# A change to a kernel

A Trainium2 kernel in raw Bass. Each change is traced through the code before it is run; then its result is given, and at the end why.

## The inputs

From the reference program:

~~~python
D_MODEL = 1024
BATCH = 1
SEQ = 256
DEPTH = 2
CHUNK = 64
Q_BLOCK = 128
EPS = 1e-6
N_A_LAYERS = DEPTH // 2
N_B_LAYERS = DEPTH - N_A_LAYERS
A_HEADS = 6
A_HEAD_DIM = 128
A_WIDTH = A_HEADS * A_HEAD_DIM
CONV_K = 4
B_HEADS = 6
QK_NOPE = 128
QK_ROPE = 64
V_HEAD = 128
Q_LORA = 256
KV_LORA = 256
B_WIDTH = B_HEADS * V_HEAD
ROPE_THETA = 10000.0
N_MEM = 256
MEM_HEADS = 4
MEM_HEAD_DIM = 64
MEM_WIDTH = MEM_HEADS * MEM_HEAD_DIM
D_FF = 2816
MIX_WIDTH = A_WIDTH + MEM_WIDTH
A_IN = 4 * A_WIDTH + 2 * A_HEADS + MEM_WIDTH
B_IN = Q_LORA + MEM_WIDTH
DEPTH_2 = 1
SSM_EXPAND = 2
SSM_D_INNER = SSM_EXPAND * D_MODEL
SSM_HEAD_DIM = 64
SSM_HEADS = SSM_D_INNER // SSM_HEAD_DIM
SSM_GROUPS = 8
SSM_HEADS_PER_GROUP = SSM_HEADS // SSM_GROUPS
SSM_STATE = 128
SSM_CONV = 4
SSM_CHUNK = 128
SSM_CONV_DIM = SSM_D_INNER + 2 * SSM_GROUPS * SSM_STATE
ATT_HEADS = 8
ATT_HEAD_DIM = 128
ATT_WIDTH = ATT_HEADS * ATT_HEAD_DIM
MOBA_BLOCK = 256
MOBA_TOPK = 3
N_BRANCHES = 2
LN_EPS = 1e-5
def setup_inputs(seed=0):
    out = dict(first_inputs(seed))
    for name, value in second_inputs(seed + 1).items():
        if name != "x":
            out[name + "_2"] = value
    for name, value in third_inputs(seed + 2).items():
        if name != "x":
            out[name + "_3"] = value
    return out
def setup_inputs(seed=0):
    import zlib
    import numpy as np
    out = dict(_drawn_inputs(seed))
    spreads = {}
    factors = {'mem_norm': 7.171,
     'b_q_norm': 6.995,
     'kv_in_norm': 4.39,
     'kv_lat_norm': 4.418,
     'ffn_norm_3': 6.903,
     'mix_norm_3': 22.776,
     'b_scale_3': 3.243}
    for name, (base, spread) in spreads.items():
        noise = np.random.default_rng([zlib.crc32(name.encode()), seed]).standard_normal(out[name].shape)
        drawn = base * np.exp(spread * noise) if base else spread * noise
        out[name] = __import__('jax').numpy.asarray(drawn.astype(out[name].dtype))
    for name, factor in factors.items():
        out[name] = (out[name] * factor).astype(out[name].dtype)
    return out
~~~

## The kernel

This version passes the check below. Parts that the changes do not touch are left out, as marked.

~~~python
from contextlib import ExitStack, contextmanager
import numpy as np
import concourse.bass as bass
from concourse import mybir
F32 = mybir.dt.float32
F32R = mybir.dt.float32r
I32 = mybir.dt.int32
ALU = mybir.AluOpType
ACT = mybir.ActivationFunctionType
AX_X = mybir.AxisListType.X
P = 128
D = 1024
T = 256
NT = T // P
DC = D // P
# ... lines 16 to 20 left out
LEAD = 3
# ... lines 22 to 30 left out
GRP = 8
HPG = 4
SH = GRP * HPG
SP_ = 64
AH = 8
# ... lines 36 to 77 left out
    def up(self, by=1):
        self.sent += by
        return self.sem, by
# ... lines 81 to 84 left out
        self.block = None
        self.wl = self.sb("weights_lo", [P, SLOTS, SLOT], F32R)
        self.raw = nc.alloc_sbuf_tensor_at("weights_raw", [P, SLOTS, SLOT], F32, offset=nc.sbuf_base - SLOTS * SLOT * 4)
        self.wh = self.sb("weights_hi", [P, SLOTS, SLOT], F32R)
# ... lines 89 to 91 left out
        self.hi = self.sb("input_hi", [P, DC, T], F32R)
        self.lo = self.sb("input_lo", [P, DC, T], F32R)
        self.acc = ctx.enter_context(nc.psum_tensor("acc", [P, 4, 512], F32))
        self.work = ctx.enter_context(nc.psum_tensor("work", [P, 4, 512], F32))
        self.root, self.rstd = self.sb("root", [P, 2 * NT]), self.sb("inverse_root", [P, T + NT])
        self.half = self.sb("half_inverse_root", [P, NT])
# ... lines 98 to 100 left out
        self.rounded = ctx.enter_context(nc.semaphore("weights_rounded"))
        self.split = ctx.enter_context(nc.semaphore("weights_split"))
        self.used = ctx.enter_context(nc.semaphore("weights_used"))
# ... lines 104 to 106 left out
        self.turned, self.fed_hi, self.fed = (self.lasting("input_" + s) for s in ("turned", "rounded", "split"))
        self.squared, self.rooted, self.inverse, self.spread, self.summed, self.ready = (
            self.lasting("input_" + s) for s in ("squared", "rooted", "inverse", "diagonal", "row_summed", "row_ready"))
        self.halved = self.lasting("input_inverse_halved")
        self.normed, self.rows_loaded, self.centred, self.scaled = (
            self.lasting(s) for s in ("residual_normed", "gain_rows_loaded", "residual_centred", "residual_scaled"))
        self.items, self.landing = [], []
        self.issued = self.n_rounded = self.n_split = 0
        self.taken = 0
# ... lines 116 to 122 left out
    def c(self, name):
        a, b = CONSTS[name]
        return self.const[:, a:b]
# ... lines 126 to 134 left out
    def stage(self, items=0, join=False):
        first = self.taken
        self.taken += items
        if not join:
            self.close()
        if self.block is None:
            self.block = ExitStack()
            self.open = self.block.enter_context(self.nc.Block())
        yield self.open, first
        for s in self.semaphores.values():
            s.base, s.sent = s.base + s.sent, 0
# ... lines 146 to 155 left out
        _, kc, cols, _ = self.items[n]
        return self.raw[:, n % SLOTS, 0:kc * cols]
    def item(self, n):
        _, kc, cols, _ = self.items[n]
# ... lines 160 to 171 left out
    def round_weights(self, act, upto):
        upto = min(upto, self.taken + LEAD)
        while self.n_rounded < min(len(self.items), upto):
            n = self.n_rounded
            _, kc, cols, gain = self.items[n]
            raw, hi = self.raw_item(n), self.item(n)[0]
            act.wait_ge(self.landed[n % SLOTS].sem, self.landing[n])
            if gain is None:
                last = self.nc.scalar.activation(self.wh[:, n % SLOTS, 0:kc * cols], raw, ACT.Copy)
            else:
                g = self.g[gain[0]]
                for k in range(kc):
                    last = self.nc.scalar.activation(hi[:, k, :], raw[:, k * cols:(k + 1) * cols], ACT.Copy,
                                                     scale=g[:, gain[1] + k:gain[1] + k + 1])
            last.then_inc(self.rounded, 1)
            self.n_rounded += 1
    def split_weights(self, dve, upto):
        upto = min(upto, self.taken + LEAD)
        while self.n_split < min(len(self.items), upto):
            n = self.n_split
            _, kc, cols, gain = self.items[n]
            raw, hi, lo = self.raw_item(n), self.item(n)[0], self.item(n)[1]
            dve.wait_ge(self.rounded, n + 1)
            if gain is None:
                last = self.nc.vector.tensor_tensor(self.wl[:, n % SLOTS, 0:kc * cols], raw,
                                                    self.wh[:, n % SLOTS, 0:kc * cols].bitcast(F32), ALU.subtract)
            else:
                g = self.g[gain[0]]
                for k in range(kc):
                    last = self.nc.vector.scalar_tensor_tensor(
                        out=lo[:, k, :], in0=raw[:, k * cols:(k + 1) * cols], scalar=g[:, gain[1] + k:gain[1] + k + 1],
                        in1=hi[:, k, :].bitcast(F32), op0=ALU.mult, op1=ALU.subtract)
            last.then_inc(self.split, 1)
            self.n_split += 1
    def arrived(self, pe, n):
        pe.wait_ge(self.split, n + 1)
    def project(self, pe, n, out, pair, before=None):
        wh, wl = self.item(n)
        hi, lo = pair
        kc, cols = wh.shape[1], wh.shape[2]
        self.arrived(pe, n)
        parts = (cols + P - 1) // P
        if before is None:
            order = [(m, k) for m in range(parts) for k in range(kc)]
        else:
            order = [(m, k) for k0 in range(0, kc, 4) for m in range(parts) for k in range(k0, min(k0 + 4, kc))]
        for m, k in order:
            c = min(P, cols - m * P)
            o, ms = out[0:c, m * T:(m + 1) * T], slice(m * P, m * P + c)
            if m == 0 and before is not None:
                before(k)
            clear = k == 0 and (m % 2 == 0 or before is None)
            self.nc.tensor.matmul(o, wh[:, k, ms], hi[:, k, :], start=clear, stop=False, skip_group_check=True)
            self.nc.tensor.matmul(o, wh[:, k, ms], lo[:, k, :], start=False, stop=False, skip_group_check=True)
            last = self.nc.tensor.matmul(o, wl[:, k, ms], hi[:, k, :], start=False, stop=(k == kc - 1), skip_group_check=True)
        last.then_inc(self.used, 1)
    def accumulate(self, pe, n, pair, first, last_item):
        wh, wl = self.item(n)
        hi, lo = pair
# ... lines 231 to 245 left out
        wh, wl = self.item(n)
        hi, lo = pair
# ... lines 248 to 258 left out
        wh, wl = self.item(n)
        hi, lo = pair
# ... lines 261 to 272 left out
        wh, wl = self.item(n)
        hi, lo = pair
        t, half = q
        kc, ts, cols = wh.shape[1], slice(t * P, (t + 1) * P), slice(half * 512, (half + 1) * 512)
# ... lines 277 to 306 left out
        t, half = q
# ... lines 308 to 319 left out
class Feed:
    def __init__(self, K, src, order, gain=None, norm=False, row=False):
        self.K, self.src, self.order, self.gain, self.norm, self.row = K, src, order, gain, norm, row
        self.turns_left = 4
    def begin(self, ready, late=False):
        K = self.K
        self.late = late
        self.ready = ready
        self.n, K.feeds = K.feeds, K.feeds + 1
# ... lines 329 to 335 left out
    def turn(self, pe, i):
        K = self.K
        t, half = self.order[i]
        pe.wait_ge(*self.ready(i))
        if i >= 2:
            pe.wait_ge(*K.fed(4 * self.n + i - 1))
        for c in range(4):
            at = half * 512 + c * P
            last = K.nc.tensor.transpose(self.bank(i)[:, c * P:(c + 1) * P], self.src[:, t, at:at + P], K.c("ident"))
        last.then_inc(*K.turned.up())
        self.turns_left -= 1
    def round_quarter(self, act, i):
        K, nc = self.K, self.K.nc
        t, half = self.order[i]
        act.wait_ge(*K.turned(4 * self.n + i + 1))
        ts = slice(t * P, (t + 1) * P)
# ... lines 352 to 361 left out
        K, nc = self.K, self.K.nc
        t, half = self.order[i]
        dve.wait_ge(*K.fed_hi(4 * self.n + i + 1))
        ts = slice(t * P, (t + 1) * P)
# ... lines 366 to 376 left out
        K, nc = self.K, self.K.nc
# ... lines 378 to 388 left out
        K, nc = self.K, self.K.nc
# ... lines 390 to 395 left out
            nc.vector.tensor_tensor(K.diag[:, :, :], K.c("ident").unsqueeze(1).to_broadcast([P, NT, P]),
                                    self.rcol.unsqueeze(2).to_broadcast([P, NT, P]), ALU.mult).then_inc(*K.spread.up())
# ... lines 398 to 403 left out
        K = self.K
# ... lines 405 to 408 left out
        K = self.K
# ... lines 410 to 415 left out
    def await_part(self, pe, t, half):
        pe.wait_ge(*self.K.fed(4 * self.n + self.order.index((t, half)) + 1))
    def before_chunk(self, pe, k):
        if k == 0:
            while self.turns_left > (0 if self.late else 1):
                self.turn(pe, 4 - self.turns_left)
        if k == 2 and self.turns_left:
            self.turn(pe, 3)
        if k in (0, 4):
            for t in range(NT):
                self.await_part(pe, t, k // 4)
# ... lines 427 to 433 left out
        self.K, self.feed, self.order = K, feed, feed.order
    def begin(self):
        K = self.K
# ... lines 437 to 444 left out
        K, feed = self.K, self.feed
# ... lines 446 to 453 left out
        K, feed = self.K, self.feed
# ... lines 455 to 465 left out
class NormTail:
    early = False
    order = BY_TOKENS
    def __init__(self, K, feed, gain, bias=None):
        self.K, self.feed, self.rows = K, feed, [v for v in (gain, bias) if v is not None]
# ... lines 471 to 474 left out
        K = self.K
# ... lines 476 to 481 left out
        K = self.K
# ... lines 483 to 487 left out
    def scalar_part(self, act):
        K, nc, feed = self.K, self.K.nc, self.feed
# ... lines 490 to 498 left out
        K.round_weights(act, K.taken + 3)
        if feed:
            feed.square_rows(act)
# ... lines 502 to 507 stand in the diff
                K.add_quarter(dve, 2 * t + half, (t, half), self.quarter_at, last_item, alpha, scale_of)
                dve.wait_ge(*K.added(self.at + 2 * t + half + 1))
                nc.vector.bn_stats(K.stats[:, t, 6 * half:6 * half + 6], xt[:, halves[half]]).then_inc(*self.step.up())
# ... lines 511 to 528 left out
            for half in range(2):
                if self.shifted:
                    dve.wait_ge(*K.centred(self.centred_at + 2 * t + half + 1))
                nc.vector.scalar_tensor_tensor(out=xt[:, halves[half]], in0=xt[:, halves[half]], scalar=rstd,
                                               in1=self.rowbuf[:, 1 if self.shifted else 0, halves[half]], op0=ALU.mult,
                                               op1=ALU.add if self.shifted else ALU.mult).then_inc(*K.normed.up())
# ... lines 535 to 541 stand in the diff
class Input:
    def __init__(self, K, src, chunks=DC, pair=None):
        self.K, self.src, self.chunks = K, src, chunks
        self.hi, self.lo = pair or (K.hi, K.lo)
        self.before = 0
        self.rounded, self.split = K.count_of("source_rounded"), K.count_of("source_split")
# ... lines 548 to 561 left out
    def before_chunk(self, pe, k):
        pe.wait_ge(*self.split(k + 1))
# ... lines 564 to 579 left out
def plan_columns(K, w, c0, n, gain=None):
    for c in range(c0, c0 + n, FSTEP):
        K.columns(w, c, min(FSTEP, c0 + n - c), w.shape[0] // P, gain)
def load_inputs(K):
    nc, A = K.nc, K.A
    rows = K.ctx2.enter_context(K.fresh("vector_rows", [P, 4, P], F32))
    cleared, turned, copied = (K.count_of(s) for s in ("rows_cleared", "transposed", "copied"))
    first_constants, vectors_loaded = K.count_of("identity_loaded"), K.count_of("vectors_loaded")
    K.arrays_loaded = [K.lasting(f"{name}_loaded") for name in ("mem", "x")]
# ... lines 589 to 597 left out
    K.g, pieces, at = {}, [], 0
    for names, v in groups:
# ... lines 600 to 602 left out
        done = 0
# ... lines 604 to 635 left out
                last = nc.tensor.transpose(K.acc[:, 0, tile * P:(tile + 1) * P], rows[:, tile, :], K.c("ident"))
# ... lines 637 to 674 left out
def rms_norm(K, src, dst, gain, chunks=DC, squares=None):
    nc = K.nc
    squared, summed, rooted, inverse, normed = (K.count_of("norm_" + s) for s in
# ... lines 678 to 705 left out
def ffn(K, feed, tail, alpha=1.0, join=True):
    nc, norm = K.nc, feed.norm
    gated, gscaled, silued, hidden, hrounded, hsplit = (K.count_of(s) for s in (
        "gate_ready", "gate_scaled", "gate_silued", "hidden_ready", "hidden_rounded", "hidden_split"))
# ... lines 710 to 821 left out
def project_out(K, src, chunks, tail, alpha=1.0, inp=None):
    nc, passed = K.nc, inp
    inp = inp or Input(K, src, chunks=chunks)
    items = chunks // 2
    with ExitStack() as e, K.stage(items, join=passed is not None) as (block, n0):
# ... lines 827 to 870 left out
def project_features(K, src, chunks, dst, pair=None):
# ... lines 872 to 910 left out
    with K.stage(join=True) as (block, _):
# ... lines 912 to 917 left out
def project_jobs(K, jobs, inp=None, norm=False, scale=None, chunks_of=None, gated=None):
    nc = K.nc
    passed, scaled, multiplied = (K.count_of("projection_" + s) for s in ("passed_on", "scaled", "multiplied"))
    with ExitStack() as e:
        tmp = e.enter_context(K.fresh("projection", [P, 2, 2, T], F32)) if norm else None
        with K.stage(len(jobs), join=isinstance(inp, Feed)) as (block, n0):
# ... lines 924 to 991 left out
def project_tokens(K, dst_of, sizes, norm=False, func=ACT.Copy):
    nc = K.nc
    passed = K.count_of("projection_passed_on")
# ... lines 995 to 1026 left out
def project_conv(K, dst, taps, inp, norm=False, bias=None):
    nc = K.nc
    zeroed, raw, tap, silued = (K.count_of("conv_" + s) for s in ("zeroed", "raw_ready", "tap_added", "silued"))
# ... lines 1030 to 1033 left out
        with K.stage(items, join=isinstance(inp, Feed)) as (block, n0):
# ... lines 1035 to 1101 left out
def attend(K, heads, terms, v_of, out_of, scale, mask=None, width=P):
    nc = K.nc
    scored, scaled, maxed, negated, exped, inverse, normed, turned, turned_copied, mixed, copied = (
        K.count_of("attention_" + s) for s in ("scored", "scaled", "maxed", "negated", "exped", "inverse",
                                             "normed", "turned", "turned_copied", "mixed", "copied"))
# ... lines 1107 to 1708 left out
def latent_keys(K, x_in):
    nc = K.nc
    with ExitStack() as e:
# ... lines 1712 to 1721 left out
        passed = K.count_of("projection_passed_on")
        with K.stage(NH // 2) as (block, n0):
# ... lines 1724 to 1727 left out
            def _(pe):
                inp.before_chunk(pe, 1)
                for i in range(NH // 2):
                    wh, wl = K.item(n0 + i)
# ... lines 1732 to 1741 left out
                    for t in range(NT):
                        for j in range(2):
                            for k in range(2):
                                o, ts = K.work[:, vb, t * T + j * P:t * T + (j + 1) * P], slice(t * P, (t + 1) * P)
# ... lines 1746 to 1768 left out
def latent_mixer(K, x_in):
    nc = K.nc
    with ExitStack() as e:
# ... lines 1772 to 1777 left out
        inp, projected = Input(K, cq, chunks=2), K.count_of("head_projected")
        W = P + ROPE
        passed = K.count_of("projection_passed_on")
        with K.stage(2) as (block, n0):
# ... lines 1782 to 1785 left out
            def _(pe):
                inp.before_chunk(pe, 1)
                for hh in range(NH):
                    wh, wl = K.item(n0 + hh // 3)
# ... lines 1790 to 1829 left out
def hybrid_attention(K, feed, dtT):
    nc, bg = K.nc, K.g["b_gate"]
    with ExitStack() as e:
        sb = lambda name, shape, dt=F32: e.enter_context(K.fresh(name, shape, dt))
        q, k, v = sb("q_att", [P, AH, T]), sb("k_att", [P, AH, T]), sb("v_att", [P, NT, D])
        gate = sb("att_gates", [P, DC, T])
# ... lines 1836 to 1863 stand in the diff
                        last = nc.tensor.matmul(K.work[:, 2 + h % 2, t * T:(t + 1) * T], q[:, h, t * P:(t + 1) * P], k[:, h, :],
                                                start=True, stop=True)
                    last.then_inc(*scored.up())
                def turn(h):
                    pe.wait_ge(*normed(2 * h + 2))
                    if h >= 2:
                        pe.wait_ge(*taken(h - 1))
                    for t in range(NT):
                        for kt in range(NT):
                            last = nc.tensor.transpose(K.acc[:, 2 + h % 2, kt * T + t * P:kt * T + (t + 1) * P],
                                                       p_[:, h % 2, t, kt * P:(kt + 1) * P], K.c("ident"))
                    last.then_inc(*turned.up())
                def mix(h):
                    pe.wait_ge(*taken(h + 1))
                    if h >= 2:
                        pe.wait_ge(*split(h - 1))
                    for kt in range(NT):
# ... lines 1881 to 1894 stand in the diff
                        pe.wait_ge(*passed(9 + g if g < 2 else 11 + g))
                    K.project_part(pe, GI + g, K.work[:, g % 2, :], (K.hi, K.lo), m)
                    if hs == 0:
# ... lines 1898 to 1914 left out
            def _(act):
# ... lines 1916 to 1918 left out
                def copy_turned(h):
                    act.wait_ge(*turned(h + 1))
                    if h >= 2:
                        act.wait_ge(*mixed(h - 1))
# ... lines 1923 to 1940 stand in the diff
                    for t in range(NT):
                        nc.scalar.activation(p_[:, hs % 2, t, :], s_[:, hs % 2, t, :], ACT.Exp, bias=st[:, hs % 2, 1, t:t + 1],
                                             accum_out=st[:, hs % 2, 2, t:t + 1]).then_inc(*exped.up())
                    if m == 1:
                        act.wait_ge(K.used, GI + g + 1)
                        nc.scalar.activation(gate[:, 2 * g:2 * g + 2, :], work(g % 2), ACT.Copy).then_inc(*passed.up())
                    if hs >= 1:
# ... lines 1948 to 1954 stand in the diff
                round_head(AH - 2)
                round_head(AH - 1)
                K.round_weights(act, OI + 1 + LEAD)
                for c in range(DC):
                    act.wait_ge(*passed(13 + c // 2))
                    nc.scalar.activation(gate[:, c, :], gate[:, c, :], ACT.Sigmoid, bias=bg[:, DC + c:DC + c + 1])\
                        .then_inc(*opened.up())
                for i in range(1, 4):
                    K.round_weights(act, OI + i + 1 + LEAD)
            @block.vector
# ... lines 1965 to 1976 stand in the diff
                        nc.vector.scalar_tensor_tensor(out=s_[:, b, :, :].rearrange("p t k -> p (t k)"), in0=K.work[:, 2 + b, :],
                                                       scalar=P ** -0.5, in1=K.c("causalmask"), op0=ALU.mult, op1=ALU.add)\
                            .then_inc(*scaled.up())
                        dve.wait_ge(*scaled(hs + 1))
# ... lines 1981 to 1983 left out
                    if 1 <= hs <= AH:
                        b = (hs - 1) % 2
                        dve.wait_ge(*exped(2 * hs))
                        nc.vector.reciprocal(st[:, b, 3, :], st[:, b, 2, :]).then_inc(*inverse.up())
                        dve.wait_ge(*inverse(hs))
# ... lines 1989 to 1996 stand in the diff
                        nc.vector.tensor_tensor(al[:, h, :], K.acc[:, h % 2, 0:T], ah[:, h, :].bitcast(F32), ALU.subtract)\
                            .then_inc(*split.up())
# ... lines 1999 to 2007 left out
def hybrid_conv(K, xbc, xdt, btok, dtT, dt, dt2, rowv, dskip, before):
# ... lines 2009 to 2011 left out
    da, acum, last_, edec, z, e_, u_, l_ = (dt2[:, i, :] for i in range(8))
    dtf = dt[:, :, :].rearrange("p t h -> p (t h)")
# ... lines 2014 to 2019 stand in the diff
        with K.stage(ITEMS, join=True) as (block, n0):
            @block.sync
            def _(sp):
                sp.wait_ge(*before)
                for i, row in enumerate((A["a_log_2"], A["dt_bias_2"])):
                    sp.dma_start(rowv[:, i, :], row.rearrange("(a h) -> a h", a=1).to_broadcast([P, SH])).then_inc(*loaded.up(16))
                with nc.allow_non_contiguous_dma(reason="one word per pair of heads"):
                    for j in range(2):
                        sp.dma_start(dskip[64 * j:64 * j + 64, :],
                                     A["d_skip_2"].rearrange("(a c j) -> a c j", a=1, j=2)[:, :, j].to_broadcast([64, 16]))\
                            .then_inc(*loaded.up(16))
# ... lines 2031 to 2050 stand in the diff
                        pe.wait_ge(*raw(i - 3))
                    K.project(pe, n0 + i, K.work[:, i % 4, :], (K.hi, K.lo))
                    if i == 0:
                        pe.wait_ge(*before)
                        for t in range(NT):
# ... lines 2056 to 2077 stand in the diff
                    act.wait_ge(K.used, n0 + i + 1)
# ... lines 2079 to 2085 stand in the diff
                        act.wait_ge(*tap(6 * (i - 1)))
                    nc.scalar.activation(pad[:, i % 2, :, 3:], K.work[:, i % 4, :].rearrange("p (m t) -> p m t", m=2), ACT.Copy)\
# ... lines 2088 to 2091 left out
                    if i == 2:
                        act.wait_ge(*loaded(64))
                        nc.scalar.activation(rowv[:, 0, :], rowv[:, 0, :], ACT.Exp).then_inc(*exps.up())
                        act.wait_ge(*vec(5))
                        nc.scalar.activation(e_, e_, ACT.Exp).then_inc(*exps.up())
# ... lines 2097 to 2120 stand in the diff
                for i in range(ITEMS):
                    K.split_weights(dve, n0 + i + 1 + LEAD)
                    dve.wait_ge(*raw(i + 1))
                    if i >= 2:
# ... lines 2125 to 2131 stand in the diff
                                                           op0=ALU.mult, op1=ALU.add).then_inc(*tap.up())
# ... lines 2133 to 2156 left out
                    if i == 4:
# ... lines 2158 to 2162 left out
                        nc.vector.scalar_tensor_tensor(
# ... lines 2164 to 2179 stand in the diff
    def before_chunk(self, pe, k):
        pe.wait_ge(*self.ready(k))
    def scalar_part(self, act):
# ... lines 2183 to 2189 stand in the diff
                                         "rows_summed", "normed", "rounded", "split", "gate_opened", "gate_mixed", "gate_added",
                                         "output_rounded", "output_split"))
    with ExitStack() as e:
        sb = lambda name, shape, dt=F32: e.enter_context(K.fresh(name, shape, dt))
        xhi = sb("y_hi", [P, 16, T], F32R)
# ... lines 2195 to 2201 stand in the diff
            @block.sync
# ... lines 2203 to 2248 left out
            def _(act):
                def round_group(g):
                    act.wait_ge(*normed(2 * g + 2))
                    nc.scalar.activation(xhi[:, 2 * g:2 * g + 2, :], xbc[:, 2 * g:2 * g + 2, :], ACT.Copy).then_inc(*rounded.up())
                def root(half):
                    act.wait_ge(*summed(4 * half + 4))
# ... lines 2255 to 2260 stand in the diff
                    if i >= 2:
                        act.wait_ge(*gated(i - 1))
                    nc.scalar.activation(zt[:, i % 2, :, :], K.work[:, i % 2, :].rearrange("p (m t) -> p m t", m=2), ACT.Silu)\
                        .then_inc(*silued.up())
# ... lines 2265 to 2290 left out
            def _(dve):
# ... lines 2292 to 2305 left out
                def norm_group(g):
                    dve.wait_ge(*rowed(g // 2 + 1))
                    for c in (2 * g, 2 * g + 1):
                        nc.vector.scalar_tensor_tensor(
                            out=xbc[:, c, :], in0=xbc[:, c, :], scalar=K.g["ssm_norm"][:, c:c + 1],
                            in1=K.work[:, 2 + (g // 2) % 2, (g % 2) * T:(g % 2 + 1) * T], op0=ALU.mult, op1=ALU.mult)\
                            .then_inc(*normed.up())
                def split_group(g):
# ... lines 2314 to 2319 stand in the diff
                        inverted(0)
# ... lines 2321 to 2338 left out
                for b in range(4):
# ... lines 2340 to 2344 left out
                    dve.wait_ge(*mixed(b + 1))
                    nc.vector.tensor_tensor(pairs(K.h, b), pairs(K.h, b), tmp[:, b % 2, :], ALU.add).then_inc(*added.up())
                    dve.wait_ge(*hi_ready(b + 1))
# ... lines 2348 to 2354 stand in the diff
        sb = lambda name, shape: e.enter_context(K.fresh(name, shape, F32))
        state = sb("ssm_state", [P, GRP, HPG * SP_])
        xdec = sb("x_dt_decayed", [P, 2, HPG, SP_])
# ... lines 2358 to 2361 left out
        rows_b, rows_s, mins, dexp, aexp, cbd, mdone, cdone, outs, ydone = (
# ... lines 2363 to 2371 stand in the diff
                        hs = slice(HPG * g, HPG * (g + 1))
# ... lines 2373 to 2384 left out
            def _(pe):
                def first(q):
                    t, g = q // GRP, q % GRP
                    ts = slice(t * P, (t + 1) * P)
# ... lines 2389 to 2394 left out
                    for r in range(HPG):
                        nc.tensor.matmul(K.work[:, q % 2, r * P:(r + 1) * P], dab[:, q % 2, r, :], K.c("tri128"),
# ... lines 2397 to 2402 stand in the diff
                    t, g = q // GRP, q % GRP
# ... lines 2404 to 2421 left out
            def _(dve):
                def take(q):
                    t, g = q // GRP, q % GRP
                    dve.wait_ge(*outs(q + 1))
                    for j in range(2):
                        y = xbc[:, 2 * g + j, t * P:(t + 1) * P]
                        last = nc.vector.scalar_tensor_tensor(out=y, in0=y, scalar=dskip[:, 2 * g + j:2 * g + j + 1],
                                                              in1=K.acc[:, q % 2, j * P:(j + 1) * P],
                                                              op0=ALU.mult, op1=ALU.add)
                    if t == 0:
                        last = nc.vector.tensor_copy(state[:, g, :], K.acc[:, 2 + q % 2, 0:HPG * SP_])
                    last.then_inc(*ydone.up())
# ... lines 2434 to 2460 left out
            def _(act):
                def spread(q):
                    t, g = q // GRP, q % GRP
                    if q >= 2:
                        act.wait_ge(*rows_s(q - 1))
# ... lines 2466 to 2471 stand in the diff
                    act.wait_ge(*mins(q + 1))
                    nc.scalar.activation(dec[:, q % 3, :, :], dec[:, q % 3, :, :], ACT.Exp).then_inc(*dexp.up())
                    if q >= GRP:
                        act.wait_ge(*outs(q - 1))
                        nc.scalar.activation(eA[:, q % 2, :, :].rearrange("p r l -> p (r l)"), K.work[:, q % 2, :], ACT.Exp)\
# ... lines 2477 to 2482 stand in the diff
        sb = lambda name, shape: e.enter_context(K.fresh(name, shape, F32))
        dtT = sb("dt_features", [SH, 1, T])
        before = hybrid_attention(K, x_in, dtT)
        xbc = sb("xbc", [P, 32, T])
        xlo = nc.alloc_sbuf_tensor_at("y_lo", [P, 16, T], F32R, offset=nc.sbuf_base - 32 * T * 4)
        inner = e.enter_context(ExitStack())
        sb = lambda name, shape: inner.enter_context(K.fresh(name, shape, F32))
        dt, xdt = sb("dt", [P, NT, SH]), sb("x_dt", [P, NT, 2 * D])
        btok = sb("b_tokens", [P, GRP, P])
# ... lines 2492 to 2501 stand in the diff
    with ExitStack() as e:
# ... lines 2503 to 2510 left out
        loaded, squared, rooted, turned, masked, step, mixed, gated = (K.count_of(s) for s in (
# ... lines 2512 to 2613 left out
def build(nc, A, out):
    with ExitStack() as ctx:
# ... lines 2616 to 2640 left out
        plan_ffn(K, A["ffn1_w_gate_2"], A["ffn1_w_up_2"], 0, 0, A["ffn1_w_down_2"], None)
# ... lines 2642 to 2652 stand in the diff
        plan_rows(K, A["w_o_2"])
# ... lines 2654 to 2731 left out
~~~

## The check

Each version is built for the chip and then run in the instruction-level simulator with its race detector on. The run must end, and the outputs must be finite and agree with the reference within bounds. A version can fail by a data race, a semaphore race, a deadlock, NaN or inf, wrong values, a read of memory that it has not written, or a refusal by the build. The simulator fills memory that was never written with NaN and refuses most reads of bytes that still belong to an earlier tile. The race detector takes semaphore waits and drains, with what follows from them, as order. Queue order serves between TensorE's matmuls and transposes, except in the row-tile case below; on another engine it does not order a compute instruction's write after an earlier compute instruction's read, whatever the distance. It also counts as data races, when nothing orders them, two engines on one PSUM bank and 32-partition quadrant, reads included; two matmuls from different row tiles of one tiling mode into one bank and quadrant; and two Pool instructions in which different Q7 cores both read or both write the same 16 partitions, the cores being counted from each operand's start partition. A wait on an engine's compute instruction covers its earlier compute instructions. Most reads of SBUF or PSUM bytes last written under another tensor's name are refused, padding included.

## Change 1, to the kernel above

~~~diff
--- before.py
+++ after.py
@@ -502,6 +502,7 @@
     def vector_part(self, dve, last_item, alpha, scale_of):
         K, nc, feed = self.K, self.K.nc, self.feed
         halves = [slice(0, 512), slice(512, 1024)]
+        K.split_weights(dve, K.taken + 2)
         for t in range(NT):
             xt, rstd, mean, var = K.x[:, t, :], K.rstd[:, T + t:T + t + 1], K.stats[:, t, 12:13], K.stats[:, t, 13:14]
             for half in range(2):
@@ -535,7 +536,6 @@
             if feed:
                 feed.split_quarter(dve, 2 * t)
                 feed.split_quarter(dve, 2 * t + 1)
-        K.split_weights(dve, K.taken + 2)
         if feed:
             feed.invert_root(dve)
         K.split_weights(dve, K.taken + 3)
@@ -1836,28 +1836,29 @@
         s_, p_, pT = (sb(name, [P, 2, NT, T]) for name in ("scores", "probs", "probs_turned"))
         st = sb("softmax_columns", [P, 2, 4, NT])
         ah, al = sb("attended_hi", [P, AH, T], F32R), sb("attended_lo", [P, AH, T], F32R)
-        passed, scored, scaled, maxed, negated, exped, inverse, normed, turned, taken, mixed, rounded, split, opened, gated = (
+        valued, passed, scored, scaled, maxed, negated, exped, inverse, normed, turned, taken, mixed, rounded, split, opened, gated = (
             K.count_of("hybrid_" + s) for s in (
-                "projected", "scored", "scaled", "maxed", "negated", "exped", "inverse", "normed", "turned",
+                "values", "projected", "scored", "scaled", "maxed", "negated", "exped", "inverse", "normed", "turned",
                 "turned_copied", "mixed", "attended_rounded", "attended_split", "gate_opened", "gated"))
         with K.stage(21, join=True) as (block, n0):
-            VI, GI, DI, OI = n0 + 8, n0 + 12, n0 + 16, n0 + 17
+            VI, QI, GI, DI, OI = n0, n0 + 4, n0 + 12, n0 + 16, n0 + 17
             work = lambda i: K.work[:, i % 4, :].rearrange("p (m t) -> p m t", m=2)
             @block.sync
             def _(sp):
                 K.load_weights(sp)
             @block.tensor
             def _(pe):
-                def tokens(j):
+                def tokens(j, t):
                     wh, wl = K.item(VI + j)
-                    K.arrived(pe, VI + j)
-                    for t in range(NT):
-                        o, ts = K.work[:, j % 4, t * T:(t + 1) * T], slice(t * P, (t + 1) * P)
-                        for c in range(DC):
-                            nc.tensor.matmul(o, K.hi[:, c, ts], wh[:, c], start=(c == 0), stop=False)
-                            nc.tensor.matmul(o, K.hi[:, c, ts], wl[:, c], start=False, stop=False)
-                            last = nc.tensor.matmul(o, K.lo[:, c, ts], wh[:, c], start=False, stop=(c == DC - 1))
-                    last.then_inc(K.used, 1)
+                    o, ts = K.work[:, 2 * t + j // 2, (j % 2) * T:(j % 2 + 1) * T], slice(t * P, (t + 1) * P)
+                    for c in range(DC):
+                        nc.tensor.matmul(o, K.hi[:, c, ts], wh[:, c], start=(c == 0), stop=False)
+                        nc.tensor.matmul(o, K.hi[:, c, ts], wl[:, c], start=False, stop=False)
+                        last = nc.tensor.matmul(o, K.lo[:, c, ts], wh[:, c], start=False, stop=(c == DC - 1))
+                    if t == NT - 1:
+                        last.then_inc(K.used, 1)
+                    elif j == 1:
+                        last.then_inc(*valued.up())
                 def scores(h):
                     pe.wait_ge(*(scaled(h - 1) if h >= 2 else passed(11 + h)))
                     for t in range(NT):
@@ -1881,14 +1882,21 @@
                         last = nc.tensor.matmul(K.acc[:, h % 2, 0:T], v[:, kt, h * P:(h + 1) * P], pT[:, h % 2, kt, :],
                                                 start=(kt == 0), stop=(kt == NT - 1))
                     last.then_inc(*mixed.up())
+                for t in range(NT):
+                    feed.turn(pe, 2 * t)
+                    feed.turn(pe, 2 * t + 1)
+                    for half in range(2):
+                        feed.await_part(pe, t, half)
+                    for j in range(2):
+                        K.arrived(pe, VI + j)
+                        tokens(j, t)
+                for j in (2, 3):
+                    K.arrived(pe, VI + j)
+                    tokens(j, 0)
+                    tokens(j, 1)
                 for i in range(8):
-                    if i >= 4:
-                        pe.wait_ge(*passed(i - 3))
-                    K.project(pe, n0 + i, K.work[:, i % 4, :], (K.hi, K.lo),
-                              (lambda c: feed.before_chunk(pe, c)) if i == 0 else None)
-                for j in range(4):
-                    pe.wait_ge(*passed(5 + j))
-                    tokens(j)
+                    pe.wait_ge(*passed((1, 3)[i] if i < 2 else i + 1))
+                    K.project(pe, QI + i, K.work[:, i % 4, :], (K.hi, K.lo))
                 for hs in range(8):
                     g, m = hs // 2, hs % 2
                     if m == 0:
@@ -1923,18 +1931,25 @@
                     nc.scalar.activation(pT[:, h % 2, :, :].rearrange("p k q -> p (k q)"), K.acc[:, 2 + h % 2, :], ACT.Copy)\
                         .then_inc(*taken.up())
                 K.round_weights(act, n0 + LEAD)
-                for i in range(12):
-                    K.round_weights(act, n0 + i + 1 + LEAD)
-                    act.wait_ge(K.used, n0 + i + 1)
-                    if i < 8:
-                        dst = (q if i < 4 else k)[:, 2 * (i % 4):2 * (i % 4) + 2, :]
-                    else:
-                        dst = v[:, :, (i - 8) * T:(i - 7) * T]
-                    nc.scalar.activation(dst, work(i), ACT.Copy).then_inc(*passed.up())
+                K.round_weights(act, VI + 1 + LEAD)
+                for p in range(2):
+                    for t in range(NT):
+                        if t == 0 and p == 0:
+                            act.wait_ge(*valued(1))
+                        else:
+                            K.round_weights(act, VI + 2 * p + 2 + LEAD)
+                            act.wait_ge(K.used, VI + 2 * p + 2)
+                        nc.scalar.activation(v[:, t, 2 * p * T:2 * (p + 1) * T], K.work[:, 2 * t + p, :], ACT.Copy)\
+                            .then_inc(*passed.up())
+                for i in range(8):
+                    K.round_weights(act, QI + i + LEAD)
+                    act.wait_ge(K.used, QI + i + 1)
+                    nc.scalar.activation((q if i < 4 else k)[:, 2 * (i % 4):2 * (i % 4) + 2, :], work(i), ACT.Copy)\
+                        .then_inc(*passed.up())
                 for hs in range(8):
                     g, m = hs // 2, hs % 2
                     if m == 0:
-                        K.round_weights(act, GI + g + 1 + LEAD)
+                        K.round_weights(act, GI + g + LEAD)
                     act.wait_ge(*negated(hs + 1))
                     if hs >= 2:
                         act.wait_ge(*turned(hs - 1))
@@ -1948,7 +1963,7 @@
                         copy_turned(hs - 1)
                     if hs >= 2:
                         round_head(hs - 2)
-                K.round_weights(act, DI + 1 + LEAD)
+                K.round_weights(act, DI + LEAD)
                 copy_turned(AH - 1)
                 act.wait_ge(K.used, DI + 1)
                 nc.scalar.activation(dtT[:, 0, :], K.work[0:SH, 0, 0:T], ACT.Copy).then_inc(*passed.up())
@@ -1965,12 +1980,10 @@
             def _(dve):
                 K.split_weights(dve, n0 + LEAD)
                 for i in range(12):
-                    K.split_weights(dve, n0 + i + 1 + LEAD)
+                    K.split_weights(dve, n0 + i + LEAD)
                 for hs in range(AH + 3):
                     if hs < AH:
                         b = hs % 2
-                        if b == 0:
-                            K.split_weights(dve, GI + hs // 2 + 1 + LEAD)
                         dve.wait_ge(*scored(hs + 1))
                         if hs >= 2:
                             dve.wait_ge(*exped(2 * (hs - 1)))
@@ -1989,8 +2002,10 @@
                         for t in range(NT):
                             nc.vector.tensor_scalar(p_[:, b, t, :], p_[:, b, t, :], st[:, b, 3, t:t + 1], None, ALU.mult)\
                                 .then_inc(*normed.up())
+                    if hs % 2 == 1 and hs < AH:
+                        K.split_weights(dve, GI + hs // 2 + LEAD)
                     if hs == AH:
-                        K.split_weights(dve, DI + 1 + LEAD)
+                        K.split_weights(dve, DI + LEAD)
                     if hs >= 3:
                         h = hs - 3
                         dve.wait_ge(*rounded(h + 1))
@@ -2014,6 +2029,7 @@
     zeroed, raw, tap, silued, vec, exps, small, summed, turned, copied = (K.count_of("conv_" + s) for s in (
         "zeroed", "raw_ready", "tap_added", "silued", "step", "exponentials", "dt_turned", "dt_summed", "x_turned", "x_copied"))
     ITEMS = 16
+    pair_of = lambda i: 8 + i if i < 4 else i - 4 if i < 12 else i
     with ExitStack() as e:
         pad = e.enter_context(K.fresh("conv_pad", [P, 2, 2, 3 + T], F32))
         summed_taps = e.enter_context(K.fresh("conv_sum", [P, 2, 2, T], F32))
@@ -2031,20 +2047,14 @@
                 K.load_weights(sp)
             @block.tensor
             def _(pe):
-                def turn_x(j):
-                    pe.wait_ge(*silued(j + 1))
-                    if j >= 3:
-                        pe.wait_ge(*copied(j - 2))
-                    for t in range(NT):
+                def turn(i):
+                    pe.wait_ge(*silued(i + 1))
+                    if i >= 3:
+                        pe.wait_ge(*copied(i - 2))
+                    for t in range(1 if i < 4 else NT):
                         for m in range(2):
-                            last = nc.tensor.transpose(K.acc[:, 1 + j % 3, t * T + m * P:t * T + (m + 1) * P],
-                                                       xbc[:, 2 * j + m, t * P:(t + 1) * P], K.c("ident"))
-                    last.then_inc(*turned.up())
-                def turn_b(j):
-                    pe.wait_ge(*silued(j + 1))
-                    pe.wait_ge(*copied(j - 2))
-                    for m in range(2):
-                        last = nc.tensor.transpose(K.acc[:, 1 + j % 3, m * P:(m + 1) * P], xbc[:, 2 * j + m, 0:P], K.c("ident"))
+                            last = nc.tensor.transpose(K.acc[:, 1 + i % 3, t * T + m * P:t * T + (m + 1) * P],
+                                                       xbc[:, 2 * pair_of(i) + m, t * P:(t + 1) * P], K.c("ident"))
                     last.then_inc(*turned.up())
                 for i in range(ITEMS):
                     if i >= 4:
@@ -2056,22 +2066,19 @@
                             last = nc.tensor.transpose(K.acc[:, 0, SH * t:SH * (t + 1)], dtT[:, 0, t * P:(t + 1) * P],
                                                        K.c("ident")[0:SH, 0:SH])
                         last.then_inc(*small.up())
-                    if i == 5:
+                    if i == 7:
                         pe.wait_ge(*vec(14))
                         nc.tensor.matmul(K.acc[:, 0, 0:NT * SH], K.c("tri128"), da, start=True, stop=True)
                         nc.tensor.matmul(K.acc[:, 0, NT * SH:2 * NT * SH], K.c("ones"), da, start=True, stop=True)\
                             .then_inc(*summed.up())
-                    if 6 <= i < 14:
-                        turn_x(i - 6)
-                    if i >= 14:
-                        turn_b(i - 6)
-                turn_b(10)
-                turn_b(11)
+                    if 3 <= i < 15:
+                        turn(i - 3)
             @block.scalar
             def _(act):
                 def silu(i):
                     act.wait_ge(*tap(6 * i + 6))
-                    nc.scalar.activation(xbc[:, 2 * i:2 * i + 2, :], summed_taps[:, i % 2, :, :], ACT.Silu).then_inc(*silued.up())
+                    c = 2 * pair_of(i)
+                    nc.scalar.activation(xbc[:, c:c + 2, :], summed_taps[:, i % 2, :, :], ACT.Silu).then_inc(*silued.up())
                 act.wait_ge(*before)
                 K.round_weights(act, n0 + LEAD)
                 for i in range(ITEMS):
@@ -2079,7 +2086,7 @@
                     if i >= 2:
                         act.wait_ge(*silued(i - 1))
                     for m in range(2):
-                        c = 2 * i + m
+                        c = 2 * pair_of(i) + m
                         nc.scalar.activation(summed_taps[:, i % 2, m, :], K.work[:, i % 4, m * T:(m + 1) * T], ACT.Identity,
                                              bias=bias[:, c:c + 1], scale=taps[3][:, c:c + 1])
                     if i >= 2:
@@ -2097,24 +2104,24 @@
                     if i == 3:
                         act.wait_ge(*vec(8))
                         nc.scalar.activation(l_, u_, ACT.Ln).then_inc(*exps.up())
-                    if i == 7:
+                    if i == 9:
                         act.wait_ge(*vec(17))
                         nc.scalar.activation(edec, edec, ACT.Exp).then_inc(*exps.up())
                 silu(ITEMS - 1)
             @block.vector
             def _(dve):
-                def take_x(j):
-                    dve.wait_ge(*turned(j + 1))
-                    for t in range(NT):
-                        last = nc.vector.tensor_tensor(
-                            xdt[:, t, 2 * j * P:2 * (j + 1) * P].rearrange("p (h i) -> p h i", i=SP_),
-                            K.acc[:, 1 + j % 3, t * T:(t + 1) * T].rearrange("p (h i) -> p h i", i=SP_),
-                            dt[:, t, 4 * j:4 * j + 4].unsqueeze(2).to_broadcast([P, 4, SP_]), ALU.mult)
+                def take(i):
+                    dve.wait_ge(*turned(i + 1))
+                    j, bank = pair_of(i), K.acc[:, 1 + i % 3, :]
+                    if i < 4:
+                        last = nc.vector.tensor_copy(btok[:, 2 * i:2 * i + 2, :].rearrange("p g n -> p (g n)"), bank[:, 0:2 * P])
+                    else:
+                        for t in range(NT):
+                            last = nc.vector.tensor_tensor(
+                                xdt[:, t, 2 * j * P:2 * (j + 1) * P].rearrange("p (h i) -> p h i", i=SP_),
+                                bank[:, t * T:(t + 1) * T].rearrange("p (h i) -> p h i", i=SP_),
+                                dt[:, t, 4 * j:4 * j + 4].unsqueeze(2).to_broadcast([P, 4, SP_]), ALU.mult)
                     last.then_inc(*copied.up())
-                def take_b(j):
-                    dve.wait_ge(*turned(j + 1))
-                    nc.vector.tensor_copy(btok[:, 2 * (j - 8):2 * (j - 7), :].rearrange("p g n -> p (g n)"),
-                                          K.acc[:, 1 + j % 3, 0:2 * P]).then_inc(*copied.up())
                 K.split_weights(dve, n0 + LEAD)
                 nc.vector.memset(pad[:, :, :, 0:3], 0.0).then_inc(*zeroed.up())
                 dve.wait_ge(*zeroed(1))
@@ -2125,7 +2132,7 @@
                         dve.wait_ge(*silued(i - 1))
                     for k in range(3):
                         for m in range(2):
-                            c, y = 2 * i + m, summed_taps[:, i % 2, m, :]
+                            c, y = 2 * pair_of(i) + m, summed_taps[:, i % 2, m, :]
                             if k:
                                 dve.wait_ge(*tap(6 * i + 2 * (k - 1) + m + 1))
                             nc.vector.scalar_tensor_tensor(out=y, in0=pad[:, i % 2, m, k:k + T], scalar=taps[k][:, c:c + 1], in1=y,
@@ -2164,16 +2171,15 @@
                             out=da.rearrange("p (t h) -> p t h", t=NT), in0=dt[:, :, :], scalar=-1.0,
                             in1=rowv[:, 0, :].unsqueeze(1).to_broadcast([P, NT, SH]), op0=ALU.mult, op1=ALU.mult)\
                             .then_inc(*vec.up())
-                    if i == 6:
+                    if i == 8:
                         dve.wait_ge(*summed(1))
                         nc.vector.tensor_copy(acum, K.acc[:, 0, 0:NT * SH]).then_inc(*vec.up())
                         nc.vector.tensor_copy(last_, K.acc[:, 0, NT * SH:2 * NT * SH]).then_inc(*vec.up())
                         dve.wait_ge(*vec(16))
                         nc.vector.tensor_tensor(edec, last_, acum, ALU.subtract).then_inc(*vec.up())
-                    if 7 <= i < 15:
-                        take_x(i - 7)
-                for j in range(8, 12):
-                    take_b(j)
+                    if 4 <= i:
+                        take(i - 4)
+        return copied(0), exps(0)
 class Passed:
     def __init__(self, ready, bank_free):
         self.ready, self.bank_free = ready, bank_free
@@ -2183,7 +2189,7 @@
         pass
     def vector_part(self, dve):
         pass
-def hybrid_gates(K, xbc, xlo):
+def hybrid_gates(K, xbc, xlo, before):
     nc, bg = K.nc, K.g["b_gate"]
     silued, gated, squared, summed, rooted, inverse, spread, rowed, normed, rounded, split, opened, mixed, added, hi_ready, lo_ready = (
         K.count_of("ssm_" + s) for s in ("z_silued", "z_gated", "squared", "columns_summed", "rooted", "inverse", "diagonals",
@@ -2195,7 +2201,7 @@
         gs, zt, sq = sb("ssm_gates", [P, DC, T]), sb("z_silu", [P, 2, 2, T]), sb("y_squares", [P, 2, 2, T])
         diag, col = sb("y_diagonals", [P, 2, 2 * NT, P]), sb("y_columns", [P, 2, GRP * NT])
         tmp = sb("gated", [P, 2, 2 * T])
-        with K.stage(20) as (block, n0):
+        with K.stage(20, join=True) as (block, n0):
             lo_done, mixed_done = lo_ready(0)[1], mixed(0)[1]
             GI, OI = n0 + 8, n0 + 12
             pairs = lambda v, b: v[:, 2 * b:2 * b + 2, :].rearrange("p c t -> p (c t)")
@@ -2255,6 +2261,7 @@
                     cols = slice(4 * NT * half, 4 * NT * (half + 1))
                     nc.scalar.activation(col[:, 0, cols], K.acc[:, 0, cols], ACT.Sqrt, bias=K.c("epsilon")[:, 1:2],
                                          scale=1.0 / (2 * P)).then_inc(*rooted.up())
+                act.wait_ge(*before)
                 for i in range(8):
                     K.round_weights(act, n0 + i + 1 + LEAD)
                     act.wait_ge(K.used, n0 + i + 1)
@@ -2314,6 +2321,7 @@
                     dve.wait_ge(*rounded(g + 1))
                     nc.vector.tensor_tensor(xlo[:, 2 * g:2 * g + 2, :], xbc[:, 2 * g:2 * g + 2, :],
                                             xhi[:, 2 * g:2 * g + 2, :].bitcast(F32), ALU.subtract).then_inc(*split.up())
+                dve.wait_ge(*before)
                 for i in range(8):
                     K.split_weights(dve, n0 + i + 1 + LEAD)
                     if i == 4:
@@ -2348,7 +2356,7 @@
                     nc.vector.tensor_tensor(pairs(K.lo, b), pairs(K.h, b), pairs(K.hi, b).bitcast(F32), ALU.subtract)\
                         .then_inc(*lo_ready.up())
         return Passed(lambda k: (lo_ready.sem, lo_done + k // 2 + 1), lambda b: (mixed.sem, mixed_done + b + 1))
-def state_space(K, xbc, xdt, btok, dt2, dskip):
+def state_space(K, xbc, xdt, btok, dt2, dskip, before):
     nc = K.nc
     da, acum, edec = dt2[:, 0, :], dt2[:, 1, :], dt2[:, 3, :]
     with ExitStack() as e:
@@ -2363,9 +2371,12 @@
             K.count_of("ssd_" + s) for s in ("rows_spread", "rows_summed", "minima", "decays", "row_exponentials",
                                            "cb_masked", "weights_ready", "c_decayed", "outputs", "taken"))
         NQ = NT * GRP
-        with K.stage() as (block, _):
+        x_taken, decayed = before
+        with K.stage(join=True) as (block, _):
             @block.gpsimd
             def _(pool):
+                pool.wait_ge(*x_taken)
+                pool.wait_ge(*decayed)
                 for q in range(NQ):
                     t, g = q // GRP, q % GRP
                     if t == 0:
@@ -2397,6 +2408,7 @@
                                          start=True, stop=True)
                     nc.tensor.matmul(K.work[:, 2 + q % 2, 0:P], xbc[:, 16 + g, ts], xbc[:, 24 + g, ts],
                                      start=True, stop=True).then_inc(*rows_s.up())
+                pe.wait_ge(*x_taken)
                 first(0)
                 first(1)
                 for q in range(NQ):
@@ -2466,6 +2478,7 @@
                     col = da[:, t * SH + HPG * g:t * SH + HPG * (g + 1)]
                     nc.scalar.activation(dab[:, q % 2, :, :], col.unsqueeze(2).to_broadcast([P, HPG, P]), ACT.Copy)\
                         .then_inc(*rows_b.up())
+                act.wait_ge(*x_taken)
                 spread(0)
                 spread(1)
                 for q in range(NQ):
@@ -2477,6 +2490,7 @@
                             .then_inc(*aexp.up())
                     if q + 2 < NQ:
                         spread(q + 2)
+        return ydone(0)
 def hybrid_mixer(K, x_in, tail):
     nc = K.nc
     with ExitStack() as e:
@@ -2492,10 +2506,10 @@
         dt2 = sb("dt_tmp", [P, 8, NT * SH])
         rowv = sb("ssm_rows", [P, 2, SH])
         dskip = sb("d_skip_columns", [P, 16])
-        hybrid_conv(K, xbc, xdt, btok, dtT, dt, dt2, rowv, dskip, before)
-        state_space(K, xbc, xdt, btok, dt2, dskip)
+        before = hybrid_conv(K, xbc, xdt, btok, dtT, dt, dt2, rowv, dskip, before)
+        before = state_space(K, xbc, xdt, btok, dt2, dskip, before)
         inner.close()
-        passed = hybrid_gates(K, xbc, xlo)
+        passed = hybrid_gates(K, xbc, xlo, before)
         project_out(K, None, DC, tail, alpha=ALPHA, inp=passed)
 def gating_mixer(K, x_in, tail):
     nc, A = K.nc, K.A
@@ -2642,11 +2656,13 @@
         w2 = A["w_in_2"]
         Z, XBC, DTC, Q = 0, 2 * D, 2 * D + 4 * D, 2 * D + 4 * D + SH
         G = Q + 3 * D
-        plan_columns(K, w2, Q, 3 * D)
+        plan_columns(K, w2, Q + 2 * D, D)
+        plan_columns(K, w2, Q, 2 * D)
         plan_columns(K, w2, G + D, D)
         plan_columns(K, w2, DTC, SH)
         plan_rows(K, A["w_att_out_2"])
-        plan_columns(K, w2, XBC, 4 * D)
+        for c, n in ((2 * D, D), (0, 2 * D), (3 * D, D)):
+            plan_columns(K, w2, XBC + c, n)
         plan_columns(K, w2, Z, 2 * D)
         plan_columns(K, w2, G, D)
         plan_rows(K, A["w_ssm_out_2"])
~~~

### Trace

1. Hunks in order.
- NormTail.vector_part: `K.split_weights(dve, K.taken + 2)` moves ahead of the token loop.
- hybrid_attention: new count `valued`; V items come first (VI = n0, QI = n0+4); tokens write `K.work` bank `2 * t + j // 2`; waits on `passed` and the weight leads change.
- hybrid_conv: `pair_of` order (B, x, C), one `turn`/`take`, acc banks 1..3, the sum moves to i = 7 and the copies to i = 8; returns `copied(0), exps(0)`.
- state_space: the stage is joined; Pool waits x_taken and decayed, PE and ACT wait x_taken; returns `ydone(0)`.
- hybrid_gates: joined, with ACT and DVE waiting `before`.
- hybrid_mixer threads the waits; the plan order changes to match.

2. Does the moved split close a loop? PE now runs turns 0 and 1, then tokens(0,0) and tokens(1,0), which need items VI and VI+1, and only then turns 2 and 3. DVE's `split_quarter(dve, 2)` depends on turn 2, so splitting two items first is what this order needs. It needs ACT to have rounded both items before its own later quarters. The start of scalar_part is left out; no printed line makes ACT wait there, so nothing shown fails.

3. V tokens. (j,t) = (0,0),(1,0) fill bank 0, columns 0:256 and 256:512; (0,1),(1,1) fill bank 2; j = 2,3 fill banks 1 and 3. Does `start=(c == 0)` on the second half harm the first? The first group has ended. The Trainium skill, on the PSUM page, says that start clears bits and not data, so it stays. `valued` rises once, at j=1, t=0; `used` rises at t=1 for each item. ACT copies bank 0 after valued(1), bank 2 after used VI+2, and banks 1 and 3 after used VI+4. Destination `v[:, t, 2*p*T:2*(p+1)*T]` holds j = 2p, 2p+1. The Feed's banks are left out; they cannot be checked against bank 0.

4. Reuse of work banks. passed 1,2,3,4 stand for banks 0,2,1,3. Q/K trips: i=0 waits 1; i=1 waits 3; i=2 waits 3 (needs 2); i=3 waits 4; i=4 waits 5, the copy of i=0; i=7 waits 8. The total is 12, so `passed(11 + h)` still covers banks 2 and 3 for h=0,1, and gates 0 and 1 wait 9 and 10, the last reads of banks 0 and 1.

5. Leads. Q/K i=7 rounds below n0+14, g=0 below n0+15, g=3 below n0+18, DI below n0+19. DVE splits below n0+14 in its loop, then item 14 at hs=1, 15 at hs=3, 16 at hs=5, 17 at hs=7. PE needs gate item 14 at hs=4. ACT rounds item 14 at hs=0, ahead of DVE's wait. No cycle appears.

6. Conv order. pair_of gives 8..11, 0..7, 12..15, matching planned columns 2D, 0, 3D. turn(0) comes at PE i=3 and turn(11) at i=14. take(0) comes at DVE i=4 and take(11) at i=15. turn(3) reuses bank 1 after copied(1); turn(11) waits copied(9), from take(8) at DVE i=12. take(4), the first to read `dt`, waits turned(5); PE issues turn(4) at i=7 after `pe.wait_ge(*vec(14))`, which covers the earlier dt steps. The sum of i=7 feeds DVE i=8, and ACT's vec(17) wait is at i=9. This part orders itself.

7. Returned counts: both returns stand after the stage has exited, where `s.base + s.sent` has been folded in. So `copied(0)` means all twelve takes, and `exps(0)` all exponentials, the last at ACT i=9.

8. Removing the stage boundary exposes memory reuse. On leaving hybrid_conv, conv_pad and conv_sum are freed, and state_space allocates from the same base. conv_pad is 2·2·259·4 = 4144 bytes per partition; conv_sum is 2·2·256·4 = 4096, spanning 4144..8240 (4160..8256 if starts round up to 32). state is 8·256·4 = 8192, spanning 0..8192. xdec follows at 8192. Therefore the first 48 bytes (or 64) of xdec slot 0 are the tail of `summed_taps[:, 1, 1, :]`. The body of K.fresh is left out; scoped allocation is read from its use with ExitStack and from the `nc.sbuf_base` offsets.

9. Who last reads that tail? `silu(ITEMS - 1)` on ACT: i=15, slot 15 % 2 = 1, both m rows, after tap(96). Does x_taken follow that read? DVE at i=15 waits silued(14), that is silu(13), writes taps up to 96, then runs take(11), which waits turned(12); that transpose needed silued(12). copied(12) thus implies neither silued(15) nor silued(16). decayed ends at ACT i=9, also earlier. Neither wait covers silu(15).

10. Who writes xdec? Pool's loop at q=0 enters `if t == 0:` and forms the head slice at once; its body is left out. Pool's two new waits are on xdt's producer and on the exponential that makes edec, the operands of "x_dt_decayed", which points to Pool writing xdec slot 0 from them. No printed Pool wait names silued or an ACT instruction after silu(15). Pool can write those bytes while ACT reads them: a write after a read between two engines with nothing ordering them.

11. Other users. ACT's spread follows silu(15) in its queue and writes dab, past xdec, beyond both conv buffers. The PE matmul over dab needs ACT's spread, whose completion covers the earlier silu writes of the C chunks; the exact wait is left out. DVE writes `state` after outs, downstream of PE. Those are sound on the lines shown; Pool is the one engine that can start from DVE's count and an old ACT count alone.

12. hybrid_gates: ydone follows outs, which follows Pool's and ACT's products, so ACT and DVE are held until the old buffers are read. PE's first projection comes behind its own last outputs. No printed fault appears.

13. Weighing: V order, banks, leads and counts agree. The open place is Pool's first xdec write over the last bytes of conv_sum, against ACT's final Silu, formerly kept apart by the stage boundary. The detector goes by order and not by timing, so a data race is the forecast; the reservations are the hidden allocator and Pool body.

Verdict before the run: it fails with a data race (chance of passing: 27 in 100).

### Result

The version failed with a data race.

~~~text
RaceCondition: Single-core race (core 0)
WRITE(x_dt_decayed_119) without proper synchronization with prior op READ(conv_sum_117) which is Activation instruction #1015, but this WRITE is only synchronized with Activation instructions through #1013.
Prior Instruction I-16730 : ACT Activation wait:S[conv_tap_added]>=168 out=[dt.float32@xbc_109_set+7680:[[8192, 128], [1, 512]]] in=[dt.float32@conv_sum_117_set+512:[[1024, 128], [1, 512]], 0, 1, 0] func=ActivationFunctionType.Silu  update:S[conv_silued]++1
Current Instruction I-17025 :  PL TensorTensor wait:S[conv_exponentials]>=4 out=[dt.float32@x_dt_decayed_119_set:[[512, 128], [1, 256]]] in=[dt.float32@x_dt_111_set:[[4096, 128], [1, 256]], dt.float32@dt_tmp_113_set+192:[[512, 128], [1, 4], [0, 64]]] op=AluOpType.mult  update:S[ssd_c_decayed]++1
~~~

## Trying a fix

Steps 8 to 10 found it: Pool's I-17025 writes `x_dt_decayed_119` after `conv_exponentials` >= 4, while ACT's I-16730, instruction #1015 (the last Silu, `conv_tap_added` >= 168), reads `conv_sum_117`. The second returned wait must name that Silu; ACT's exponentials come earlier, so it covers them too.

~~~diff
--- before.py
+++ after.py
@@ -2180,5 +2180,5 @@
                     if 4 <= i:
                         take(i - 4)
-        return copied(0), exps(0)
+        return copied(0), silued(0)
 class Passed:
     def __init__(self, ready, bank_free):
~~~

After the stage, `silued(0)` stands for all sixteen Silus, so Pool starts xdec after the last read of conv_sum, and the exponential into `edec` is covered as an earlier ACT instruction. ACT never waits on Pool inside the conv stage, so no cycle arises. The risk is a second race in the left-out bodies of the joined state_space and hybrid_gates stages; the printed waits seem to order them. Chance of passing: 85 in 100.

The patched version passed the check.

The pass confirms that `silued(0)` cures the race: Pool's first product now follows the last Silu. It gives up only Pool's start ahead of that Silu, which the shared bytes forbid. `decayed` keeps its name but now carries the Silu count. That ACT waits on no Pool work in the conv stage rests partly on left-out lines. The patched version was not run on a chip.

## Why change 1 failed

The rule comes from the message: a write needs synchronization with another engine's earlier read of the same bytes. Before the change, the stage boundary of `with K.stage() as (block, _):` kept the two apart.

The Trainium skill's architecture overview says that engines run in parallel and that unsynced access to the same memory is a real hazard. A chip could feed the Silu overwritten values.

The trace in hindsight. The deciding steps are 8 to 10, and they hold.

Steps 8 and 10 rested on left-out lines, the body of `K.fresh` and Pool's product. The failing run settles that the two buffers share bytes, though not how many, and that Pool multiplies `x_dt` by `dt_tmp` at +192, which is 3 * 64 and so `edec`. The left-out start of `scalar_part` in step 2, the Feed's banks in step 3 and the hidden waits in step 11 gave no failure in the patched version, which keeps those lines.

To carry over. When a stage boundary is replaced by returned waits while scoped buffers are freed and reused, list the last read and the last write of every freed buffer on each engine. Check that the first write of the reused bytes on each engine is ordered after them, directly or through other waits, and not merely after the producers of its own operands.
